# Output projection regrouped from four 256-column passes to three passes of 256, 384 and 384 columns, with the split-weight tiles and the product scratch moved to match

A Trainium2 kernel in raw Bass, reviewed for correctness before it was run.

## The reference

~~~python
import jax, jax.numpy as jnp
from jax import lax
import numpy as np
D_MODEL = 1024
BATCH = 1
SEQ = 128
DEPTH = 2
DEC_BATCH = 1
DEC_SEQ = 1024
PAST_LEN = 128
GRID_W = 64
EPS = 1e-6
N_BRANCH = 3
FN_WIDTH = D_MODEL // 4
FN_GROUPS = 4
POOL_WINDOWS = (2, 4, 8, 16)
POOL_WIDTH = D_MODEL // 4
POOL_GC = POOL_WIDTH // len(POOL_WINDOWS)
N_HEADS = 8
QK_NOPE = D_MODEL // 16
QK_ROPE = D_MODEL // 32
V_DIM = D_MODEL // 16
Q_RANK = D_MODEL // 4
KV_RANK = D_MODEL // 8
ATT_WIDTH = N_HEADS * V_DIM
ROPE_THETA = 10000.0
Q_BLOCK = 128
IN_SIZES = (FN_WIDTH, FN_WIDTH, POOL_WIDTH, POOL_WIDTH, Q_RANK, KV_RANK, QK_ROPE, ATT_WIDTH, N_BRANCH * D_MODEL)
IN_WIDTH = sum(IN_SIZES)
kernel_name = "hybrid_fourier_pool_mla_diffusion_step"
def _rmsnorm(x, g):
    xf = x.astype(jnp.float32)
    r = lax.rsqrt(jnp.mean(xf * xf, axis=-1, keepdims=True) + EPS)
    return (xf * r).astype(x.dtype) * g
def _split_cols(p):
    parts, off = [], 0
    for s in IN_SIZES:
        parts.append(p[..., off:off + s])
        off += s
    return parts
def _axial_rope(L, dtype):
    rows = L // GRID_W
    t = jnp.arange(L)
    row = jnp.repeat(jnp.arange(rows), GRID_W).astype(jnp.float32)
    col = (t % GRID_W).astype(jnp.float32)
    half = QK_ROPE // 2
    freqs = ROPE_THETA ** (-jnp.arange(0, half, 2, dtype=jnp.float32) / half)
    ar = row[:, None] * freqs
    ac = col[:, None] * freqs
    cos = jnp.concatenate([jnp.cos(ar), jnp.cos(ar), jnp.cos(ac), jnp.cos(ac)], axis=-1)
    sin = jnp.concatenate([jnp.sin(ar), jnp.sin(ar), jnp.sin(ac), jnp.sin(ac)], axis=-1)
    return cos.astype(dtype), sin.astype(dtype)
def _rot_half(x):
    h = x.shape[-1] // 2
    return jnp.concatenate([-x[..., h:], x[..., :h]], axis=-1)
def _apply_rope(x, cos, sin):
    half = QK_ROPE // 2
    rx = jnp.concatenate([_rot_half(x[..., :half]), _rot_half(x[..., half:])], axis=-1)
    return x * cos + rx * sin
def _fourier_mix(u):
    B, L, _ = u.shape
    ug = u.reshape(B, L, FN_GROUPS, FN_WIDTH // FN_GROUPS).astype(jnp.float32)
    f = jnp.fft.fft2(ug, axes=(1, 3), norm="ortho").real
    return f.reshape(B, L, FN_WIDTH).astype(u.dtype)
def _pool_mix(u, pool_w, pool_scale):
    B, L, _ = u.shape
    uf = u.astype(jnp.float32)
    cs = jnp.concatenate([jnp.zeros((B, 1, POOL_WIDTH), jnp.float32), jnp.cumsum(uf, axis=1)], axis=1)
    t = jnp.arange(L)
    outs = []
    for gi, w in enumerate(POOL_WINDOWS):
        left = w // 2
        right = w - 1 - left
        lo = jnp.clip(t - left, 0, L - 1)
        hi = jnp.clip(t + right, 0, L - 1)
        cnt = (hi - lo + 1).astype(jnp.float32)
        csg = cs[..., gi * POOL_GC:(gi + 1) * POOL_GC]
        outs.append((csg[:, hi + 1] - csg[:, lo]) / cnt[None, :, None])
    pooled = (jnp.concatenate(outs, axis=-1) - uf).astype(u.dtype)
    pg = pooled.reshape(B, L, len(POOL_WINDOWS), POOL_GC)
    mixed = jnp.einsum('blgc,gcd->blgd', pg, pool_w).reshape(B, L, POOL_WIDTH)
    return mixed * pool_scale
def _block_attention(q, k, v):
    B, Lq, H, Dq = q.shape
    nb = Lq // Q_BLOCK
    qb = q.reshape(B, nb, Q_BLOCK, H, Dq).transpose(1, 0, 2, 3, 4)
    scale = Dq ** -0.5
    def one(qblk):
        s = jnp.einsum('bqhd,bkhd->bhqk', qblk, k, preferred_element_type=jnp.float32) * scale
        p = jax.nn.softmax(s, axis=-1).astype(v.dtype)
        return jnp.einsum('bhqk,bkhd->bqhd', p, v)
    o = lax.map(one, qb)
    return o.transpose(1, 0, 2, 3, 4).reshape(B, Lq, H, v.shape[-1])
def _layer(h, mod, w, rope, ctx):
    B, L, _ = h.shape
    shift, scale, gate = jnp.split(mod, 3, axis=-1)
    xn = _rmsnorm(h, w['norm_g']) * (1.0 + scale[..., None, :]) + shift[..., None, :]
    a_in, a_z, b_in, b_z, q_lat, kv_lat, k_rope, c_z, g_all = _split_cols(xn @ w['w_in'])
    ya = (_fourier_mix(a_in) * jax.nn.silu(a_z)) @ w['w_br_a']
    yb = (_pool_mix(b_in, w['pool_w'], w['pool_scale']) * jax.nn.silu(b_z)) @ w['w_br_b']
    q = (_rmsnorm(q_lat, w['q_norm_g']) @ w['w_q_up']).reshape(B, L, N_HEADS, QK_NOPE + QK_ROPE)
    q_nope, q_rope = q[..., :QK_NOPE], q[..., QK_NOPE:]
    ckv = _rmsnorm(kv_lat, w['kv_norm_g'])
    if rope is not None:
        cos, sin = rope
        q_rope = _apply_rope(q_rope, cos[:, None, :], sin[:, None, :])
        k_rope_p = _apply_rope(k_rope, cos, sin)
    else:
        k_rope_p = k_rope
    q_full = jnp.concatenate([q_nope, q_rope], axis=-1)
    if ctx is not None:
        ckv_all = jnp.concatenate([ckv, ctx[0]], axis=1)
        kr_all = jnp.concatenate([k_rope_p, ctx[1]], axis=1)
    else:
        ckv_all, kr_all = ckv, k_rope_p
    Lk = ckv_all.shape[1]
    kv = (ckv_all @ w['w_kv_up']).reshape(B, Lk, N_HEADS, QK_NOPE + V_DIM)
    k_nope, v = kv[..., :QK_NOPE], kv[..., QK_NOPE:]
    k = jnp.concatenate([k_nope, jnp.broadcast_to(kr_all[:, :, None, :], (B, Lk, N_HEADS, QK_ROPE))], axis=-1)
    o = _block_attention(q_full, k, v).reshape(B, L, ATT_WIDTH)
    yc = (o * jax.nn.silu(c_z)) @ w['w_br_c']
    g = jax.nn.sigmoid(g_all).reshape(B, L, N_BRANCH, D_MODEL)
    y = g[:, :, 0] * ya + g[:, :, 1] * yb + g[:, :, 2] * yc
    h_new = h + gate[..., None, :] * (y @ w['w_out'])
    return h_new, ckv, k_rope
def setup_inputs(seed: int = 0) -> dict:
    key = jax.random.key(seed)
    ks = jax.random.split(key, 24)
    f32 = jnp.float32
    def nrm(k, shape, s):
        return jax.random.normal(k, shape, f32) * s
    return {
        'x_prompt': nrm(ks[0], (BATCH, SEQ, D_MODEL), 1.0),
        'x_sample': nrm(ks[1], (DEC_BATCH, DEC_SEQ, D_MODEL), 1.0),
        'cache_ckv': nrm(ks[2], (DEC_BATCH, DEPTH, PAST_LEN, KV_RANK), 1.0),
        'cache_krope': nrm(ks[3], (DEC_BATCH, DEPTH, PAST_LEN, QK_ROPE), 1.0),
        'c': nrm(ks[4], (DEC_BATCH, D_MODEL), 1.0),
        'c_ctx': nrm(ks[5], (D_MODEL,), 1.0),
        'norm_g': 1.0 + nrm(ks[6], (DEPTH, D_MODEL), 0.02),
        'w_mod': nrm(ks[7], (DEPTH, D_MODEL, 3 * D_MODEL), 0.5 * D_MODEL ** -0.5),
        'b_mod': nrm(ks[8], (DEPTH, 3 * D_MODEL), 0.01),
        'w_in': nrm(ks[9], (DEPTH, D_MODEL, IN_WIDTH), D_MODEL ** -0.5),
        'pool_w': nrm(ks[10], (DEPTH, len(POOL_WINDOWS), POOL_GC, POOL_GC), POOL_GC ** -0.5),
        'pool_scale': 1.0 + nrm(ks[11], (DEPTH, POOL_WIDTH), 0.02),
        'q_norm_g': 1.0 + nrm(ks[12], (DEPTH, Q_RANK), 0.02),
        'w_q_up': nrm(ks[13], (DEPTH, Q_RANK, N_HEADS * (QK_NOPE + QK_ROPE)), Q_RANK ** -0.5),
        'kv_norm_g': 1.0 + nrm(ks[14], (DEPTH, KV_RANK), 0.02),
        'w_kv_up': nrm(ks[15], (DEPTH, KV_RANK, N_HEADS * (QK_NOPE + V_DIM)), KV_RANK ** -0.5),
        'w_br_a': nrm(ks[16], (DEPTH, FN_WIDTH, D_MODEL), FN_WIDTH ** -0.5),
        'w_br_b': nrm(ks[17], (DEPTH, POOL_WIDTH, D_MODEL), POOL_WIDTH ** -0.5),
        'w_br_c': nrm(ks[18], (DEPTH, ATT_WIDTH, D_MODEL), ATT_WIDTH ** -0.5),
        'w_out': nrm(ks[19], (DEPTH, D_MODEL, D_MODEL), D_MODEL ** -0.5),
        'final_norm_g': 1.0 + nrm(ks[20], (D_MODEL,), 0.02),
    }
def reference(x_prompt, x_sample, cache_ckv, cache_krope, c, c_ctx, norm_g, w_mod, b_mod, w_in, pool_w,
              pool_scale, q_norm_g, w_q_up, kv_norm_g, w_kv_up, w_br_a, w_br_b, w_br_c, w_out, final_norm_g):
    rope = _axial_rope(x_sample.shape[1], x_sample.dtype)
    hp, hs = x_prompt, x_sample
    ckv_list, kr_list = [], []
    for l in range(DEPTH):
        w = {'norm_g': norm_g[l], 'w_in': w_in[l], 'pool_w': pool_w[l], 'pool_scale': pool_scale[l],
             'q_norm_g': q_norm_g[l], 'w_q_up': w_q_up[l], 'kv_norm_g': kv_norm_g[l], 'w_kv_up': w_kv_up[l],
             'w_br_a': w_br_a[l], 'w_br_b': w_br_b[l], 'w_br_c': w_br_c[l], 'w_out': w_out[l]}
        mod_ctx = jax.nn.silu(c_ctx) @ w_mod[l] + b_mod[l]
        mod_lat = jax.nn.silu(c) @ w_mod[l] + b_mod[l]
        hp, ckv_l, kr_l = _layer(hp, mod_ctx, w, None, None)
        ckv_list.append(ckv_l)
        kr_list.append(kr_l)
        hs, _, _ = _layer(hs, mod_lat, w, rope, (cache_ckv[:, l], cache_krope[:, l]))
    y_prompt = _rmsnorm(hp, final_norm_g)
    y_sample = _rmsnorm(hs, final_norm_g)
    new_ckv = jnp.stack(ckv_list, axis=1)
    new_krope = jnp.stack(kr_list, axis=1)
    return (y_prompt, y_sample, new_ckv, new_krope)
_drawn_inputs = setup_inputs
def setup_inputs(seed=0):
    import zlib
    import numpy as np
    out = dict(_drawn_inputs(seed))
    spreads = {}
    factors = {'cache_ckv': 8.0,
     'cache_krope': 8.0,
     'norm_g': 2.944,
     'b_mod': 3.979,
     'pool_scale': 8.0,
     'q_norm_g': 8.0,
     'w_q_up': 2.746,
     'kv_norm_g': 2.918,
     'final_norm_g': 2.947}
    for name, (base, spread) in spreads.items():
        noise = np.random.default_rng([zlib.crc32(name.encode()), seed]).standard_normal(out[name].shape)
        drawn = base * np.exp(spread * noise) if base else spread * noise
        out[name] = __import__('jax').numpy.asarray(drawn.astype(out[name].dtype))
    for name, factor in factors.items():
        out[name] = (out[name] * factor).astype(out[name].dtype)
    return out
~~~

## The kernel before

This version passed the check below.

Parts that the change does not touch are left out, as marked.

~~~python
import numpy as np
from concourse import mybir
from concourse.alu_op_type import AluOpType as ALU
F32 = mybir.dt.float32
F32R = mybir.dt.float32r
ACT = mybir.ActivationFunctionType
AX = mybir.AxisListType
P = 128
D = 1024
DEPTH = 2
SEQ = 128
LAT = 1024
PAST = 128
TOK = LAT + SEQ
TT = TOK // P
KF = D // P
CH = 384
NCH = TOK // CH
CT = CH // P
HEADS = 8
NOPE, ROPE, VDIM = 64, 32, 64
QR, KVR = 256, 128
KEYS = LAT + PAST + SEQ
KS = KEYS // P
EPS = 1e-6
GRID_W = 64
WINDOWS = (2, 4, 8, 16)
COL_AIN, COL_AZ, COL_BIN, COL_BZ, COL_Q, COL_KV, COL_CZ, COL_G = 0, 256, 512, 768, 1024, 1280, 1440, 1952
LATENT = QR + KVR + 32
TOK_UNITS = tuple((COL_AIN + P * i, P) for i in range(2)) + tuple((COL_Q + P * i, min(P, LATENT - P * i)) for i in range(4))
FEAT_COLS = tuple(COL_BIN + P * i for i in range(2)) + tuple(COL_AZ + P * i for i in range(2)) \
    + tuple(COL_BZ + P * i for i in range(2)) + tuple(COL_CZ + P * i for i in range(4))
PAD = 8
SAMPLE0, PROMPT0, POOLW = PAD, PAD + LAT + 2 * PAD, LAT + SEQ + 4 * PAD
KVW = 224
def make_tables():
# ... lines 37 to 69 left out
    sign = np.tile(np.r_[-np.ones(8), np.ones(8)], 2)
# ... lines 71 to 77 left out
    for g, w in enumerate(WINDOWS):
        rows = slice(64 * (g % 2), 64 * (g % 2) + 64)
        for e, (start, length) in enumerate(((0, LAT), (LAT - PAD, LAT), (0, SEQ), (SEQ - PAD, SEQ))):
            pos = start + np.arange(PAD)
            lo = np.clip(pos - w // 2, 0, length - 1)
            hi = np.clip(pos + w - 1 - w // 2, 0, length - 1)
            edge[rows, g // 2, e] = w / (hi - lo + 1.0)
    return {"seq_dft": seq_dft, "chan_dft": chan, "rope_rows": rope_rows, "q_scale": q_scale,
            "edge": edge, "ident": np.eye(P), "vec_zero": np.zeros((P, 2, P))}
def bank_plan():
# ... lines 88 to 94 left out
    for l in range(DEPTH):
        add(l, "tok", 0, 3, 2 * TT)
        add(l, "feat", 0, 6, 3 * len(FEAT_COLS))
        add(l, "turn", 0, 6, 14)
# ... lines 99 to 103 left out
        add(l, "score", 0, 5, HEADS * (3 * TT - 2))
        add(l, "mixed", 5, 1, HEADS * GROUPS)
        add(l, "gate", 0, 3, 3 * 3 * KF)
        add(l, "branch", 3, 3, 3 * 3 * KF)
        if l == 0:
            add(l, "later", 6, 2, later(GATE_ROWS)[0])
        add(l, "gbc", 6, 2, 4)
        if l == 0:
            add(l, "last", 6, 2, len(LATER) - later(GATE_ROWS)[0])
        add(l, "out", 0, 6, 4 * TT)
        if l + 1 < DEPTH:
            add(l + 1, "norm", 6, 2, NCH * KF)
    used = [0] * 8
    plan = {}
    for key, first, banks, count in phases:
        plan[key] = (first, banks, [used[first + i] for i in range(banks)])
        for i in range(banks):
            used[first + i] += len(range(i, count, banks))
    return plan
GATE_ROWS = 17
BRANCH_TILES = ((0, 2), (2, 4), (4, 8))
LATER = [(0, m) for m in range(16, 24)] + [(l, m) for l in range(1, DEPTH) for m in range(24)]
NORM_IN_OUT = {5: (0, 0, 3), 6: (0, 3, 6), 7: (0, 6, 8)}
NORM_IN_ROWS = {1: 1, 4: 2}
def later(u):
    return range(len(LATER) * u // (3 * KF), len(LATER) * (u + 1) // (3 * KF))
def later_item(n):
    n0 = later(GATE_ROWS)[0]
    return ("later", n) if n < n0 else ("last", n - n0)
TILES = HEADS * TT
GROUPS = 5
K_CHUNKS = ((0, 512), (512, 1024), (1024, 1280))
# ... lines 136 to 140 left out
STEPS = TILES + 3
PE_STEP = (("turn", 0), ("score", 0), ("mix", 0), ("turn", 1), ("score", 1), ("mix", 1),
           ("turn", 2), ("score", 2), ("mix", 2))
DVE_STEP = (("beside", 0), ("unmix", 0), ("low", 0), ("sum", 0), ("max", 0), ("low", 1),
            ("max", 1), ("low", 2))
BESIDE_STEPS = (1, 2, 3, 4, 5, 6)
# ... lines 147 to 160 left out
VALUE_PARTS = ((0, 9), (9, 10))
# ... lines 162 to 188 left out
def hybrid_step(nc, x_prompt, x_sample, cache_ckv, cache_krope, c, c_ctx, norm_g, w_mod, b_mod, w_in,
# ... lines 190 to 192 left out
    base = 16512
    class Region:
        def __init__(self, start, size):
            self.at, self.end = start, start + size
        def put(self, name, shape, dt=F32):
            t = nc.alloc_sbuf_tensor_at(name, [P] + shape, dt, offset=self.at)
            self.at += (4 * int(np.prod(shape)) + 31) // 32 * 32
            assert self.at <= self.end, name
            return t
    SZ_BR, SZ_RAW, SZ_XY, SZ_R2, SZ_WS, SZ_S = 36864, 16384, 73728, 36864, 16384, 17408
    at = base
    starts = {}
    for name, size in (("br", SZ_BR), ("ws", SZ_WS), ("raw", SZ_RAW), ("xy", SZ_XY), ("r2", SZ_R2), ("s", SZ_S)):
        starts[name] = (at, size)
        at += size
    def region(name):
        return Region(*starts[name])
    const = Region(at, 229344 - at)
    ident = const.put("ident", [P])
    kept_at = const.at
    q_scale = const.put("q_scale", [TOK])
    qtmp_at = const.at
    qtmp = const.put("q_value", [2, CH])
    r = Region(qtmp_at, 1536)
    gq_rows = r.put("gq_rows", [QR])
    gkv_rows = r.put("gkv_rows", [KVR])
    pool_mat = const.put("pool_mat", [2, P])
    r = Region(kept_at, 4 * 2 * TOK)
    XB = r.put("branch_high_ab", [2, TOK], F32R)
    const.at = r.end
    gateB = Region(kept_at, 4 * 2 * TOK).put("gate_rows", [2, D])
    rope_at = const.at
    rope = const.put("rope", [2, 8, ROPE])
    rot_tmp = const.put("rot_tmp", [8, ROPE])
    r = Region(rope_at, 3072)
    rinvT = r.put("sum_inv_rows", [2, 2 * P])
    mixed_out = r.put("mixed_out", [2 * P])
    r = Region(rope_at, 3072)
    mod_sums = r.put("mod_sums", [2, 2, P])
    mod_pair = r.put("mod_pair", [2])
# ... lines 233 to 245 left out
    partmax = const.put("partmax", [2, 4])
    partsum = const.put("partsum", [2, 4])
    rowsum = const.put("rowsum", [2])
    sum_inv = const.put("sum_inv", [2])
    BR = region("br").put("branch", [KF, TOK])
    BS = region("br").put("branch_split", [KF, TOK], F32R)
    windows = Region(starts["br"][0] + SZ_BR - 2 * 4 * POOLW, 2 * 4 * POOLW)
    winA = windows.put("winA", [POOLW])
    winB = windows.put("winB", [POOLW])
    tmpw = Region(starts["br"][0] + 32768, 4096).put("tmpw", [2, 256])
    bs = region("br").put("split_br", [4, 2, KF, P], F32R)
    wlat = Region(starts["br"][0] + 4 * 2 * 2 * KF * P, SZ_BR + SZ_WS).put("split_latent", [2, KF, LATENT], F32R)
    raw = region("raw").put("raw", [4, KF, P])
    r = region("xy")
    XH = r.put("xn_high", [KF, TOK], F32R)
    XL = r.put("xn_low", [KF, TOK], F32R)
    r = region("xy")
    qhatT = r.put("qhatT", [2, TOK])
    V = r.put("values", [KS, HEADS * VDIM])
    kT = r.put("kT", [2, 2, KEYS], F32R)
    dft_at = r.at
    qT = r.put("qT", [2, 2, TOK], F32R)
    P0 = r.put("probs0", [TOK])
    r = Region(dft_at, starts["xy"][0] + SZ_XY - dft_at)
    seq_dft = r.put("seq_dft", [9, 2 * P])
    chan_dft = r.put("chan_dft", [3, P])
    XR = r.put("spectrum", [2, 2, 6, P])
    H = region("r2").put("rows", [TT, D])
    Y = region("r2").put("merged", [KF, TOK])
    r = region("r2")
    atok = r.put("fourier_in", [TT, 256])
    qlat = r.put("qlat", [TT, QR])
    kvk = r.put("kvk", [KS, KVW])
    binp = r.put("pool_in", [2, POOLW])
    r = region("r2")
    PT = r.put("probsT", [2, 2, 9, 2 * P], F32R)
    ws = region("ws").put("split_ws", [2, 2, KF, P], F32R)
    r = region("ws")
    dft_sd = r.put("dft_sd", [8, 256])
    U = r.put("dft_u", [8, 256])
    r = region("ws")
    P1 = r.put("probs1", [TOK])
    vh = r.put("head_values", [KS, 4, VDIM], F32R)
    PTp = r.put("probsT_prompt", [2, P], F32R)
    r = region("s")
    wq_raw = r.put("wq_raw", [2, HEADS * (NOPE + ROPE)])
    wkv = r.put("wkv", [HEADS * P])
    ckvT = r.put("ckvT", [KEYS])
    wq = r.put("wq_head", [2, 2, P])
    r = region("s")
    xhat = r.put("xhat", [CT, D])
    final_at = r.at
    vtmp = r.put("xn_value", [3, CH])
    finalB = Region(final_at, 4 * D).put("final_rows", [D])
    r = region("s")
    sig = r.put("sigmoids", [3, CH])
    prod = r.put("products", [2, CH])
    wbr_at = r.at
    wbr = r.put("branch_weights", [2, 4, P])
    wbr_high = r.put("branch_weights_high", [2, 4, P], F32R)
    wbr_low = Region(wbr_at, 4 * 2 * 4 * P).put("branch_weights_low", [2, 4, P], F32R)
    r = region("ws")
    vec_rows = r.put("vec_rows", [P])
    mod_flat = r.put("mod_flat", [16, P])
    PS = nc.alloc_psum_tensor("ps", [P, 8, 512], F32)
    sems = {}
    def S(name):
        if name not in sems:
            sems[name] = nc.alloc_semaphore(name)
# ... lines 315 to 318 left out
    SMALL = 16 * 13
# ... lines 320 to 335 left out
    units = []
    unit_at = {}
    def unit(key, srcs, split, release):
        unit_at[key] = len(units)
        units.append((srcs, split, release))
    n_split = 0
    split_plan = []
    last_in = {}
    def split_unit(key, srcs, dest, release):
        nonlocal n_split
        unit(key, srcs, n_split, None)
        split_plan.append((unit_at[key], dest, last_in.get(dest)))
        last_in[dest] = release
        n_split += 1
    def wcols(w, l, c0, width=P):
        return w[l].rearrange("(k p) n -> p k n", p=P)[:, :, c0:c0 + width]
    for m in range(16):
        unit(("mod", 0, m), [(0, KF, wcols(w_mod, 0, m * P))], None, (0, "mod", m))
    for l in range(DEPTH):
        for u, (c0, width) in enumerate(TOK_UNITS):
            split_unit(("tok", l, u), [(0, KF, wcols(w_in, l, c0, width))], 2 + u if u < 2 else 4 + u,
                       (l, "tok", (TT if u < 2 else 2 * TT) - 1))
        last_in[0] = (l, "tok", 2 * TT - 1)
        for u, c0 in enumerate(FEAT_COLS):
            split_unit(("feat", l, u), [(0, KF, wcols(w_in, l, c0))], 2 + u if u < 2 else u % 2, (l, "feat", 3 * u + 2))
        for u in range(3 * KF):
            split_unit(("gate", l, u), [(0, KF, wcols(w_in, l, COL_G + (u // KF) * D + (u % KF) * P))],
                       u % 2, (l, "gate", 3 * u + 2))
            for n in (later(u) if l == 0 else ()):
                lm, m = LATER[n]
                unit(("later", n), [(0, KF, wcols(w_mod, lm, m * P))], None, (16 * (n + 1),))
        for u in range(8):
            split_unit(("out", l, u), [(0, KF, wcols(w_out, l, u * P))], (0, 1, 2, 3, 4, 5, 0, 1)[u],
                       (l, "out", (u // 2) * TT + TT - 1))
        for d in range(6, 10):
            last_in[d] = (l, "out", 4 * TT - 1)
    arrivals = [0] * 4
    arrived_at = []
    for n, (srcs, _, _) in enumerate(units):
        arrivals[n % 4] += 16 * len(srcs)
        arrived_at.append(arrivals[n % 4])
    def split_dest(d):
        if d >= 6:
            return wlat[:, :, :, P * (d - 6):min(P * (d - 5), LATENT)]
        return ws[:, d] if d < 2 else bs[:, d - 2]
    def raw_unit(n):
        return raw[:, n % 4, :, 0:units[n][0][0][2].shape[-1]]
    split_no = {u: k for k, (u, _, _) in enumerate(split_plan)}
    split_k = {key: split_no[n] for key, n in unit_at.items() if n in split_no}
    def turned_place(m, gg, part):
        h, j = divmod(m, TT)
# ... lines 387 to 394 left out
    def arrived(eng, n):
        eng.wait_ge(raw_in[n % 4], arrived_at[n])
    def load_units(sp, lo, hi):
        for n in range(lo, hi):
            srcs = units[n][0]
            if n >= 4:
                _, k, release = units[n - 4]
                if k is not None:
                    sp.wait_ge(S("split_low"), k + 1)
                elif len(release) == 1:
                    sp.wait_ge(S("mod_sum"), release[0])
# ... lines 406 to 409 left out
    def load_branch(sp, l, u):
        b3, j = divmod(u, KF)
        k0, k1 = BRANCH_TILES[b3]
        sp.dma_start(wbr[:, u % 2, 0:k1 - k0, :], wcols((w_br_a, w_br_b, w_br_c)[b3], l, j * P))\
            .then_inc(S(f"branch_in{u % 2}"), 16)
    def branch_high(k):
# ... lines 416 to 422 left out
    Y_PIECES = [(ch, j) for ch in range(NCH) for j in range(KF - 1)] + [(ch, KF - 1) for ch in range(NCH)]
# ... lines 424 to 430 left out
    def _(sp):
        sp.dma_start(ident[:], tab["ident"]).then_inc(S("ident_in"), 16)
        for row, src in ((0, b_mod[0].rearrange("(r p) -> r p", p=P)), (24, b_mod[1].rearrange("(r p) -> r p", p=P)),
# ... lines 434 to 436 left out
                         (76, c_ctx.rearrange("(r p) -> r p", p=P))):
            sp.dma_start(vec_rows[row:row + src.shape[0], :], src).then_inc(S("vec_in"), 16)
        xs = x_sample[0].rearrange("(t p) d -> p t d", p=P)
        def load_rows(t):
# ... lines 441 to 446 left out
        for dst, src in ((q_scale, "q_scale"), (edge, "edge"), (pool_mat, "vec_zero")):
            sp.dma_start(dst[:], tab[src]).then_inc(S("const_in"), 16)
        for t in range(CT, 2 * CT):
            load_rows(t)
        load_units(sp, unit_at[("tok", 0, 2)], unit_at[("tok", 0, 4)])
        for t in range(2 * CT, TT):
            load_rows(t)
        for l in range(DEPTH):
            for ch in range(NCH):
                low_done(sp, KF * ((l * NCH) + ch + 1))
                sl = slice(ch * CH, (ch + 1) * CH)
                sp.dma_start(park_hi[:, :, sl], XH[:, :, sl].bitcast(F32)).then_inc(S("parked"), 16)
                sp.dma_start(park_lo[:, :, sl], XL[:, :, sl].bitcast(F32)).then_inc(S("parked"), 16)
                if ch == 0:
                    load_units(sp, unit_at[("tok", l, 4)], unit_at[("tok", l, 5)] + 1)
            load_units(sp, unit_at[("feat", l, 0)], unit_at[("feat", l, 1)] + 1)
            sp.dma_start(gq_rows[:], q_norm_g[l:l + 1, :].broadcast_to([P, QR])).then_inc(S("small_in"), 16)
            sp.dma_start(gkv_rows[:], kv_norm_g[l:l + 1, :].broadcast_to([P, KVR])).then_inc(S("small_in"), 16)
# ... lines 465 to 470 left out
            if l:
                for dst, src in ((q_scale, "q_scale"), (pool_mat, "vec_zero")):
                    sp.dma_start(dst[:], tab[src]).then_inc(S("const_in"), 16)
            sp.wait_ge(S("const_in"), 48 + 32 * l)
            for g in range(4):
                o = 64 * (g % 2)
                sp.dma_start(pool_mat[o:o + 64, g // 2, o:o + 64], pool_w[l, g]).then_inc(S("small_in"), 16)
            load_units(sp, unit_at[("feat", l, 2)], unit_at[("feat", l, 9)] + 1)
            sp.wait_ge(S("lat_ready"), l + 1)
            sp.dma_start(new_ckv[0, l], kvk[:, 9, 0:KVR]).then_inc(S("stored"), 16)
# ... lines 481 to 484 left out
            sp.dma_start(chan_dft[:], tab["chan_dft"]).then_inc(S("dft_in"), 16)
            load_units(sp, unit_at[("gate", l, 0)], unit_at[("gate", l, 0)] + 4)
            filled(sp, l, "attn", attn[("k", HEADS - 1, 2)])
            for u in range(2):
# ... lines 489 to 493 left out
            sp.wait_ge(S("v_ready"), HEADS * (l + 1))
            back(XH, park_hi, 0, KF, "xn_back")
            back(XL, park_lo, 3, 4, "xn_back")
            filled(sp, l, "score", HEADS * (3 * TT - 2) - 1)
            back(XL, park_lo, 0, 3, "xn_back")
            back(XL, park_lo, 4, 6, "xn_back")
            filled(sp, l, "attn", attn[("t", TILES - 2, 2)])
            for ch in range(NCH):
                back(XL, park_lo, 6, KF, f"xn_back{ch}", ch)
            at_unit = unit_at[("gate", l, 0)] + 4
            for u in range(2, 3 * KF):
                if u > 2:
                    filled(sp, l, "branch", 3 * (u - 3) + 2)
                    load_branch(sp, l, u - 1)
                load_units(sp, at_unit, unit_at[("gate", l, u)] + 1)
                at_unit = max(at_unit, unit_at[("gate", l, u)] + 1)
            filled(sp, l, "branch", 3 * (3 * KF - 3) + 2)
            load_branch(sp, l, 3 * KF - 1)
            load_units(sp, at_unit, unit_at[("out", l, 3)] + 1)
            y_low_done(sp, l, NCH - 1)
            for t in range(TT):
                if l == 0:
                    src = xs[:, t, :] if t < 8 else x_prompt[0]
                else:
                    src = rows_mid[:, t, :]
                sp.dma_start(H[:, t, :], src).then_inc(S(f"rows_in{t // CT}"), 16)
            if l + 1 == DEPTH:
                sp.dma_start(finalB[:], final_norm_g.rearrange("(a d) -> a d", a=1).broadcast_to([P, D])).then_inc(S("final_in"), 16)
            hi = unit_at[("tok", l + 1, 3)] + 1 if l + 1 < DEPTH else len(units)
            load_units(sp, unit_at[("out", l, 4)], hi)
            if l + 1 < DEPTH:
                for t in range(TT):
                    sp.wait_ge(S("rows_added"), 4 * TT * l + 3 * TT + t + 1)
                    sp.dma_start(rows_mid[:, t, :], H[:, t, :]).then_inc(S(f"mid_out{t // CT}"), 16)
            else:
                ys = y_sample[0].rearrange("(t p) d -> p t d", p=P)
                for t in range(TT):
                    sp.wait_ge(S("y_rows"), t + 1)
                    sp.dma_start(ys[:, t, :] if t < 8 else y_prompt[0], H[:, t, :]).then_inc(S("y_out"), 16)
        sp.wait_ge(S("stored"), 16 * 2 * DEPTH)
        sp.wait_ge(S("y_out"), 16 * TT)
    @block.scalar
    def _(act):
        a = nc.scalar
        def split_high(key):
            k = split_k[key]
            n, dest, free_after = split_plan[k]
            arrived(act, n)
            if free_after:
                filled(act, *free_after)
            a.activation(split_dest(dest)[:, 0], raw_unit(n), ACT.Copy).then_inc(S("split_high"), 1)
        def squares(l, ch, out=xhat):
            if l and out is not xhat:
                act.wait_ge(S("rows_added"), 4 * TT * l)
            if l * NCH + ch:
                act.wait_ge(S("roots"), l * NCH + ch)
            for tt in range(CT):
                t = ch * CT + tt
                if tt and out is not xhat:
                    act.wait_ge(S("squares"), (l * NCH + ch) * CT + tt)
                if l == 0:
                    rows_arrived(act, ch, 1)
                else:
                    act.wait_ge(S("rows_added"), 4 * TT * (l - 1) + 3 * TT + t + 1)
                a.activation(out[:, tt, :] if out is xhat else out, H[:, t, :], ACT.Square, accum_out=ssq[:, tt:tt + 1])\
                    .then_inc(S("squares"), 1)
        def roots(l, ch):
            act.wait_ge(S("mean_sq"), l * NCH + ch + 1)
            a.activation(root[:], ssq[:], ACT.Sqrt).then_inc(S("roots"), 1)
        def norm_values(l, ch, f0, f1):
            for f in range(f0, f1):
                n = ch * KF + f
                b = filled(act, l, "norm", n)
# ... lines 567 to 580 left out
        roots(0, 0)
        split_high(("tok", 0, 0))
        norm_values(0, 0, 0, 4)
        split_high(("tok", 0, 1))
        norm_values(0, 0, 4, KF)
        for l in range(DEPTH):
# ... lines 587 to 591 left out
            for p in range(2):
                for t in range(TT):
                    b = filled(act, l, "tok", p * TT + t)
                    if t == 0:
                        act.wait_ge(S("xhat"), 9 * l + (9 if p else 3))
# ... lines 597 to 601 left out
                    else:
                        s = t if t < 8 else 9
                        a.activation(qlat[:, t, :], PS[:, b, 0:QR], ACT.Copy)
                        ins = a.activation(kvk[:, s, 0:LATENT - QR], PS[:, b, QR:LATENT], ACT.Copy)
                    ins.then_inc(bank_free[b], 1)
                    if p == 0 and t + 1 in NORM_IN_ROWS:
                        norm_values(l, NORM_IN_ROWS[t + 1], 0, KF)
                    if p == 0 and t in (2, 5):
                        for u in ((2, 3) if t == 2 else (4, 5)):
                            split_high(("tok", l, u))
                    if p == 1 and t in (3, 5):
                        split_high(("feat", l, t // 5))
            if l:
                act.wait_ge(S("rows_added"), 4 * TT * l)
            for u in range(10):
                if u == 1:
                    act.wait_ge(S("lat_mean"), l + 1)
                    a.activation(lat_root[:], lat_ssq[:], ACT.Sqrt).then_inc(S("lat_root"), 1)
                if 1 <= u < 9:
                    split_high(("feat", l, u + 1))
                for ch in range(NCH):
                    b = filled(act, l, "feat", 3 * u + ch)
                    if u < 2:
# ... lines 625 to 679 left out
            def lift(hh, gr):
                G = hh * GROUPS + gr
# ... lines 682 to 745 left out
            def y_high(ch, j):
# ... lines 747 to 749 left out
                if j == KF - 1:
                    act.wait_ge(S("y_sum"), 48 * l + 45 + ch + 1)
                a.activation(XH[:, j, sl], Y[:, j, sl], ACT.Copy).then_inc(S("y_high"), 1)
            for n in range(24):
                if n == KF:
# ... lines 755 to 794 left out
            else:
                for ch in range(NCH):
                    act.wait_ge(S("roots"), DEPTH * NCH + ch)
                    squares(DEPTH, ch)
                    act.wait_ge(S("mean_sq"), DEPTH * NCH + ch + 1)
                    a.activation(root[:], ssq[:], ACT.Sqrt).then_inc(S("roots"), 1)
    @block.gpsimd
    def _(pool):
        g = nc.gpsimd
        def split_low(key):
            k = split_k[key]
            n, dest, _ = split_plan[k]
            pool.wait_ge(S("split_high"), k + 1)
            d = split_dest(dest)
            g.tensor_tensor(d[:, 1], raw_unit(n), d[:, 0].bitcast(F32), ALU.subtract).then_inc(S("split_low"), 1)
        def norm_low(l, ch, f0=0, f1=KF):
            for f in range(f0 + f0 % 2, f1, 2):
# ... lines 812 to 820 left out
        for l in range(DEPTH):
# ... lines 822 to 872 left out
            def gated(hh, gr):
                own_done()
                done["gated"] += 1
                G = hh * GROUPS + gr
# ... lines 877 to 907 left out
            def merged(u, ch):
# ... lines 909 to 915 left out
                g.tensor_tensor(Y[:, u % KF, sl], Y[:, u % KF, sl], prod[:, q % 2, :], ALU.add).then_inc(S("y_sum"), 1)
            split_low(("gate", l, 0))
            split_low(("gate", l, 1))
            branch_weights_low(0)
            for u in range(24):
                if u < 23:
                    for ch in (range(NCH) if u >= KF else ()):
                        merged(u, ch)
                if u + 1 < 24:
                    branch_weights_low(u + 1)
                if u + 2 < 24:
                    split_low(("gate", l, u + 2))
            split_low(("out", l, 0))
            split_low(("out", l, 1))
            for u in (2, 3):
                split_low(("out", l, u))
            for p in range(4):
                for t in range(TT):
                    n = p * TT + t
                    if l + 1 < DEPTH and p == 3 and t in (1, 2):
                        split_low(("tok", l + 1, t - 1))
                    if t == 5 and p in (0, 1):
                        split_low(("out", l, 4 + 2 * p))
                        split_low(("out", l, 5 + 2 * p))
                    read_out(pool, l, "out", n)
                    if p == 0:
                        rows_arrived(pool, t // CT, l + 2)
                    dst = H[:, t, p * 256:(p + 1) * 256]
                    g.tensor_tensor(dst, dst, tmpw[:, n % 2, :], ALU.add).then_inc(S("rows_added"), 1)
                    if l + 1 < DEPTH and p == 3 and t in NORM_IN_OUT:
                        norm_low(l + 1, *NORM_IN_OUT[t])
    @block.vector
    def _(dve):
        v = nc.vector
        def norm_factors(l, ch):
            gch = l * NCH + ch
            dve.wait_ge(S("squares"), CT * (gch + 1))
            v.tensor_scalar(ssq[:], ssq[:], 1.0 / D, EPS, ALU.mult, ALU.add).then_inc(S("mean_sq"), 1)
            dve.wait_ge(S("roots"), gch + 1)
# ... lines 955 to 960 left out
        def final_rows(ch):
            norm_factors(DEPTH, ch)
            if ch == 0:
                dve.wait_ge(S("final_in"), 16)
            for tt in range(CT):
                t = ch * CT + tt
                v.scalar_tensor_tensor(H[:, t, :], H[:, t, :], rinv[:, tt:tt + 1], finalB[:], ALU.mult,
                                       ALU.mult).then_inc(S("y_rows"), 1)
        def norm_dve(l, ch, f0=0, f1=KF):
            for f in range(f0, f1):
                n = ch * KF + f
                read_out(dve, l, "norm", n)
                if l and f == 0:
                    filled(dve, l - 1, "out", 3 * TT + ch * CT + CT - 1)
                sl = slice(ch * CH, (ch + 1) * CH)
                v.tensor_copy(XH[:, f, sl], vtmp[:, n % 3, :]).then_inc(S("xn_high"), 1)
                if f % 2:
                    dve.wait_ge(S("xn_high"), l * NCH * KF + n + 1)
                    v.tensor_tensor(XL[:, f, sl], vtmp[:, n % 3, :], XH[:, f, sl].bitcast(F32), ALU.subtract)\
                        .then_inc(S("xn_low_odd"), 1)
        def later_modulation(n):
            l, m = LATER[n]
            b = filled(dve, 0, *later_item(n))
# ... lines 984 to 990 left out
        def mod_products(n):
            nu = unit_at[("later", n)]
            arrived(dve, nu)
            for k in range(KF):
# ... lines 995 to 1023 left out
        for l in range(DEPTH):
# ... lines 1025 to 1198 left out
            def unmix(hh, gr):
                G = hh * GROUPS + gr
# ... lines 1201 to 1229 left out
            def y_low(ch, j):
                sl = slice(ch * CH, (ch + 1) * CH)
                dve.wait_ge(S("y_high"), l * NCH * KF + Y_PIECES.index((ch, j)) + 1)
                v.tensor_tensor(XL[:, j, sl], Y[:, j, sl], XH[:, j, sl].bitcast(F32), ALU.subtract)\
                    .then_inc(S("y_low"), 1)
            def branch_tile_low(k):
# ... lines 1236 to 1238 left out
            def gated_product(u, ch):
# ... lines 1240 to 1242 left out
                if u < KF:
                    dst = Y[:, u, ch * CH:(ch + 1) * CH]
                else:
                    q = n - 3 * KF
                    if q >= 2:
                        dve.wait_ge(S("y_sum"), 48 * l + q - 1)
                    dst = prod[:, q % 2, :]
                v.tensor_tensor(dst, PS[:, b, 0:CH], sig[:, ch, :], ALU.mult).then_inc(bank_free[b], 1)
            for u in range(3 * KF):
                if l == 0:
# ... lines 1253 to 1258 left out
                if u == GATE_ROWS:
                    for n in range(4):
                        b = filled(dve, l, "gbc", n)
                        v.tensor_copy(gateB[:, n // 2, (n % 2) * 512:(n % 2) * 512 + 512], PS[:, b, :])\
                            .then_inc(bank_free[b], 1)
                if u < 3 * KF - 1:
# ... lines 1265 to 1272 left out
                read_out(dve, l, "branch", n)
                sl = slice(ch * CH, (ch + 1) * CH)
                v.tensor_tensor(Y[:, KF - 1, sl], Y[:, KF - 1, sl], prod[:, (n - 3 * KF) % 2, :], ALU.add)\
                    .then_inc(S("y_sum"), 1)
                for j in pieces:
                    y_low(2, j)
                y_low(ch, KF - 1)
            for n in range(4):
                read_out(dve, l, "gbc", n)
            for p in range(4):
                for t in range(TT):
                    n = p * TT + t
                    b = filled(dve, l, "out", n)
                    if n >= 2:
                        dve.wait_ge(S("rows_added"), 4 * TT * l + n - 1)
                    v.tensor_tensor(tmpw[:, n % 2, :], PS[:, b, 0:256], gateB[:, int(t == 8), p * 256:(p + 1) * 256],
                                    ALU.mult).then_inc(bank_free[b], 1)
                    if l + 1 < DEPTH and p == 3:
                        if t == 4:
                            norm_factors(l + 1, 0)
                            norm_rows(0)
                        if t in NORM_IN_OUT:
                            norm_dve(l + 1, *NORM_IN_OUT[t])
                    if l + 1 == DEPTH and p == 3 and t in (4, 7):
                        final_rows((t - 4) // 3)
                if l == 0 and p == 0:
                    for n in later(3 * KF - 1):
                        later_modulation(n)
                    dve.wait_ge(S("mod_ready"), len(LATER))
                    scales(1)
            if l + 1 == DEPTH:
                final_rows(2)
    @block.tensor
    def _(pe):
        mm = nc.tensor.matmul
        def three_pass(out, wh, wl, xh, xl, first, last):
            mm(out, wh, xh, start=first, stop=False)
            mm(out, wh, xl, start=False, stop=False)
            return mm(out, wl, xh, start=False, stop=last)
        def mod_item(m):
            b = pe_takes(pe, 0, "mod", m)
            nu = unit_at[("mod", 0, m)]
            arrived(pe, nu)
            for k in range(KF):
# ... lines 1317 to 1344 left out
        for l in range(DEPTH):
            for p in range(2):
                pe.wait_ge(S("split_low"), split_k[("tok", l, 5 if p else 1)] + 1)
                for t in range(TT):
                    if p == 0 and t % CT == 0:
                        low_done(pe, KF * (l * NCH + t // CT + 1))
                    b = pe_takes(pe, l, "tok", p * TT + t)
                    sl = slice(t * P, (t + 1) * P)
                    out = PS[:, b, 0:LATENT if p else 256]
                    for k in range(KF):
                        wh, wl = (wlat[:, i, k, :] if p else bs[:, 0:2, i, k, :] for i in range(2))
                        if p == 0 and t in NORM_IN_ROWS:
                            norm_turn(l, NORM_IN_ROWS[t], k, k + 1)
# ... lines 1358 to 1377 left out
            for u in range(10):
                if u == 8:
                    pool_products()
                pe.wait_ge(S("split_low"), split_k[("feat", l, u)] + 1)
                for ch in range(NCH):
                    columns("feat", l, u, ch, 3 * u + ch)
# ... lines 1384 to 1473 left out
            def mix(hh, gr, kts):
                G = hh * GROUPS + gr
# ... lines 1476 to 1522 left out
            for u in range(3 * KF):
                for n in (later(u - 1) if l == 0 and u else ()):
                    mod_rows(n)
                pe.wait_ge(S("split_low"), split_k[("gate", l, u)] + 1)
                for ch in range(NCH):
                    if u == 0:
# ... lines 1529 to 1538 left out
                    pe.wait_ge(S("br_low"), KF * l + k1)
                pe.wait_ge(S("wbr_low"), l * 3 * KF + u + 1)
                for ch in range(NCH):
                    b = pe_takes(pe, l, "branch", 3 * u + ch)
                    sl = slice(ch * CH, (ch + 1) * CH)
                    for k in range(k0, k1):
                        ins = three_pass(PS[:, b, 0:CH], wbr_high[:, u % 2, k - k0, :], wbr_low[:, u % 2, k - k0, :],
                                         branch_high(k)[:, sl], BS[:, k, sl], k == k0, k == k1 - 1)
                    ins.then_inc(bank_full[b], 1)
            for p in range(4):
                pe.wait_ge(S("split_low"), split_k[("out", l, 2 * p + 1)] + 1)
                w = (ws[:, 0:2], bs[:, 0:2], bs[:, 2:4], ws[:, 0:2])[p]
                for t in range(TT):
                    if p == 0 and t % CT == 0:
                        y_low_done(pe, l, t // CT)
                    b = pe_takes(pe, l, "out", p * TT + t)
                    sl = slice(t * P, (t + 1) * P)
                    for k in range(KF):
                        ins = three_pass(PS[:, b, 0:256], XH[:, k, sl], XL[:, k, sl], w[:, :, 0, k, :], w[:, :, 1, k, :],
                                         k == 0, k == KF - 1)
                    ins.then_inc(bank_full[b], 1)
                    if l == 0 and p == 0 and t == 2:
                        for n in later(3 * KF - 1):
                            mod_rows(n)
                    if l + 1 < DEPTH and p == 3 and t in NORM_IN_OUT:
                        norm_turn(l + 1, *NORM_IN_OUT[t])
    block_cm.__exit__(None, None, None)
_INS = ["x_prompt", "x_sample", "cache_ckv", "cache_krope", "c", "c_ctx", "norm_g", "w_mod", "b_mod", "w_in",
        "pool_w", "pool_scale", "q_norm_g", "w_q_up", "kv_norm_g", "w_kv_up", "w_br_a", "w_br_b", "w_br_c",
        "w_out", "final_norm_g"]
_OUTS = [(1, SEQ, D), (1, LAT, D), (1, DEPTH, SEQ, KVR), (1, DEPTH, SEQ, ROPE)]
def kernel(**inputs):
    import numpy as _np
    import concourse.bacc as _bacc
# ... lines 1573 to 1576 left out
    for name in _INS:
        a = _np.ascontiguousarray(inputs[name])
        arrays[f"in_{name}"] = a
        args.append(nc.dram_tensor(f"in_{name}", a.shape, _mybir.dt.from_np(a.dtype), kind="ExternalInput").ap())
    for name, a in make_tables().items():
        a = _np.ascontiguousarray(a, dtype=_np.float32)
        arrays[f"tab_{name}"] = a
        tab[name] = nc.dram_tensor(f"tab_{name}", a.shape, _mybir.dt.float32, kind="ExternalInput").ap()
    outs = [nc.dram_tensor(f"out_{i}", s, _mybir.dt.float32, kind="ExternalOutput").ap() for i, s in enumerate(_OUTS)]
    park = [nc.dram_tensor(n, s, _mybir.dt.float32).ap()
# ... lines 1587 to 1591 left out
~~~

## The change

The output projection is cut from 4×9 to 3×9 PSUM groups by widening two of its passes to 384 columns, so each stationary tile of Y serves more moving columns. To let three weight tiles form one moving operand, `bs` becomes six contiguous tiles over the end of `br` and all of `ws`, so `ws[0]` and `ws[1]` are also `bs[4]` and `bs[5]`. `tmpw` moves to the front of `br` and grows to 384 columns, and `wlat` shifts up by 4096 bytes. The release points, bank plan, `rows_added` counts and Pool split schedule are renumbered for three passes.

~~~diff
--- before.py
+++ after.py
@@ -109,9 +109,9 @@
             add(l, "later", 6, 2, later(GATE_ROWS)[0])
         add(l, "gbc", 6, 2, 4)
         if l == 0:
             add(l, "last", 6, 2, len(LATER) - later(GATE_ROWS)[0])
-        add(l, "out", 0, 6, 4 * TT)
+        add(l, "out", 0, 6, 3 * TT)
         if l + 1 < DEPTH:
             add(l + 1, "norm", 6, 2, NCH * KF)
     used = [0] * 8
     plan = {}
@@ -122,8 +122,11 @@
     return plan
 GATE_ROWS = 17
 BRANCH_TILES = ((0, 2), (2, 4), (4, 8))
 LATER = [(0, m) for m in range(16, 24)] + [(l, m) for l in range(1, DEPTH) for m in range(24)]
+OUT_COLS = ((0, 256), (256, 640), (640, 1024))
+OUT_TILES = ((4, 6), (0, 3), (3, 6))
+OUT_DEST = (0, 1, 2, 3, 4, 5, 0, 1)
 NORM_IN_OUT = {5: (0, 0, 3), 6: (0, 3, 6), 7: (0, 6, 8)}
 NORM_IN_ROWS = {1: 1, 4: 2}
 def later(u):
     return range(len(LATER) * u // (3 * KF), len(LATER) * (u + 1) // (3 * KF))
@@ -251,11 +254,11 @@
     BS = region("br").put("branch_split", [KF, TOK], F32R)
     windows = Region(starts["br"][0] + SZ_BR - 2 * 4 * POOLW, 2 * 4 * POOLW)
     winA = windows.put("winA", [POOLW])
     winB = windows.put("winB", [POOLW])
-    tmpw = Region(starts["br"][0] + 32768, 4096).put("tmpw", [2, 256])
-    bs = region("br").put("split_br", [4, 2, KF, P], F32R)
-    wlat = Region(starts["br"][0] + 4 * 2 * 2 * KF * P, SZ_BR + SZ_WS).put("split_latent", [2, KF, LATENT], F32R)
+    tmpw = Region(starts["br"][0], 4096).put("tmpw", [2, CH])
+    bs = Region(starts["br"][0] + 4096, SZ_BR + SZ_WS - 4096).put("split_br", [6, 2, KF, P], F32R)
+    wlat = Region(starts["br"][0] + 4096 + 4 * 2 * 2 * KF * P, SZ_BR + SZ_WS).put("split_latent", [2, KF, LATENT], F32R)
     raw = region("raw").put("raw", [4, KF, P])
     r = region("xy")
     XH = r.put("xn_high", [KF, TOK], F32R)
     XL = r.put("xn_low", [KF, TOK], F32R)
@@ -354,9 +357,9 @@
     for l in range(DEPTH):
         for u, (c0, width) in enumerate(TOK_UNITS):
             split_unit(("tok", l, u), [(0, KF, wcols(w_in, l, c0, width))], 2 + u if u < 2 else 4 + u,
                        (l, "tok", (TT if u < 2 else 2 * TT) - 1))
-        last_in[0] = (l, "tok", 2 * TT - 1)
+        last_in[0] = last_in[1] = (l, "tok", 2 * TT - 1)
         for u, c0 in enumerate(FEAT_COLS):
             split_unit(("feat", l, u), [(0, KF, wcols(w_in, l, c0))], 2 + u if u < 2 else u % 2, (l, "feat", 3 * u + 2))
         for u in range(3 * KF):
             split_unit(("gate", l, u), [(0, KF, wcols(w_in, l, COL_G + (u // KF) * D + (u % KF) * P))],
@@ -364,12 +367,12 @@
             for n in (later(u) if l == 0 else ()):
                 lm, m = LATER[n]
                 unit(("later", n), [(0, KF, wcols(w_mod, lm, m * P))], None, (16 * (n + 1),))
         for u in range(8):
-            split_unit(("out", l, u), [(0, KF, wcols(w_out, l, u * P))], (0, 1, 2, 3, 4, 5, 0, 1)[u],
-                       (l, "out", (u // 2) * TT + TT - 1))
+            split_unit(("out", l, u), [(0, KF, wcols(w_out, l, u * P))], OUT_DEST[u],
+                       (l, "out", (u + 1) // 3 * TT + TT - 1))
         for d in range(6, 10):
-            last_in[d] = (l, "out", 4 * TT - 1)
+            last_in[d] = (l, "out", 3 * TT - 1)
     arrivals = [0] * 4
     arrived_at = []
     for n, (srcs, _, _) in enumerate(units):
         arrivals[n % 4] += 16 * len(srcs)
@@ -508,9 +511,9 @@
                 load_units(sp, at_unit, unit_at[("gate", l, u)] + 1)
                 at_unit = max(at_unit, unit_at[("gate", l, u)] + 1)
             filled(sp, l, "branch", 3 * (3 * KF - 3) + 2)
             load_branch(sp, l, 3 * KF - 1)
-            load_units(sp, at_unit, unit_at[("out", l, 3)] + 1)
+            load_units(sp, at_unit, unit_at[("out", l, 4)] + 1)
             y_low_done(sp, l, NCH - 1)
             for t in range(TT):
                 if l == 0:
                     src = xs[:, t, :] if t < 8 else x_prompt[0]
@@ -519,12 +522,12 @@
                 sp.dma_start(H[:, t, :], src).then_inc(S(f"rows_in{t // CT}"), 16)
             if l + 1 == DEPTH:
                 sp.dma_start(finalB[:], final_norm_g.rearrange("(a d) -> a d", a=1).broadcast_to([P, D])).then_inc(S("final_in"), 16)
             hi = unit_at[("tok", l + 1, 3)] + 1 if l + 1 < DEPTH else len(units)
-            load_units(sp, unit_at[("out", l, 4)], hi)
+            load_units(sp, unit_at[("out", l, 5)], hi)
             if l + 1 < DEPTH:
                 for t in range(TT):
-                    sp.wait_ge(S("rows_added"), 4 * TT * l + 3 * TT + t + 1)
+                    sp.wait_ge(S("rows_added"), 3 * TT * l + 2 * TT + t + 1)
                     sp.dma_start(rows_mid[:, t, :], H[:, t, :]).then_inc(S(f"mid_out{t // CT}"), 16)
             else:
                 ys = y_sample[0].rearrange("(t p) d -> p t d", p=P)
                 for t in range(TT):
@@ -543,9 +546,9 @@
                 filled(act, *free_after)
             a.activation(split_dest(dest)[:, 0], raw_unit(n), ACT.Copy).then_inc(S("split_high"), 1)
         def squares(l, ch, out=xhat):
             if l and out is not xhat:
-                act.wait_ge(S("rows_added"), 4 * TT * l)
+                act.wait_ge(S("rows_added"), 3 * TT * l)
             if l * NCH + ch:
                 act.wait_ge(S("roots"), l * NCH + ch)
             for tt in range(CT):
                 t = ch * CT + tt
@@ -553,9 +556,9 @@
                     act.wait_ge(S("squares"), (l * NCH + ch) * CT + tt)
                 if l == 0:
                     rows_arrived(act, ch, 1)
                 else:
-                    act.wait_ge(S("rows_added"), 4 * TT * (l - 1) + 3 * TT + t + 1)
+                    act.wait_ge(S("rows_added"), 3 * TT * (l - 1) + 2 * TT + t + 1)
                 a.activation(out[:, tt, :] if out is xhat else out, H[:, t, :], ACT.Square, accum_out=ssq[:, tt:tt + 1])\
                     .then_inc(S("squares"), 1)
         def roots(l, ch):
             act.wait_ge(S("mean_sq"), l * NCH + ch + 1)
@@ -611,9 +614,9 @@
                             split_high(("tok", l, u))
                     if p == 1 and t in (3, 5):
                         split_high(("feat", l, t // 5))
             if l:
-                act.wait_ge(S("rows_added"), 4 * TT * l)
+                act.wait_ge(S("rows_added"), 3 * TT * l)
             for u in range(10):
                 if u == 1:
                     act.wait_ge(S("lat_mean"), l + 1)
                     a.activation(lat_root[:], lat_ssq[:], ACT.Sqrt).then_inc(S("lat_root"), 1)
@@ -928,22 +931,22 @@
             split_low(("out", l, 0))
             split_low(("out", l, 1))
             for u in (2, 3):
                 split_low(("out", l, u))
-            for p in range(4):
+            for p in range(3):
+                o0, o1 = OUT_COLS[p]
                 for t in range(TT):
                     n = p * TT + t
-                    if l + 1 < DEPTH and p == 3 and t in (1, 2):
+                    if l + 1 < DEPTH and p == 2 and t in (1, 2):
                         split_low(("tok", l + 1, t - 1))
-                    if t == 5 and p in (0, 1):
-                        split_low(("out", l, 4 + 2 * p))
-                        split_low(("out", l, 5 + 2 * p))
+                    if p < 2 and t in (1, 5):
+                        split_low(("out", l, 4 + 2 * p + t // 5))
                     read_out(pool, l, "out", n)
                     if p == 0:
                         rows_arrived(pool, t // CT, l + 2)
-                    dst = H[:, t, p * 256:(p + 1) * 256]
-                    g.tensor_tensor(dst, dst, tmpw[:, n % 2, :], ALU.add).then_inc(S("rows_added"), 1)
-                    if l + 1 < DEPTH and p == 3 and t in NORM_IN_OUT:
+                    dst = H[:, t, o0:o1]
+                    g.tensor_tensor(dst, dst, tmpw[:, n % 2, 0:o1 - o0], ALU.add).then_inc(S("rows_added"), 1)
+                    if l + 1 < DEPTH and p == 2 and t in NORM_IN_OUT:
                         norm_low(l + 1, *NORM_IN_OUT[t])
     @block.vector
     def _(dve):
         v = nc.vector
@@ -970,9 +973,9 @@
             for f in range(f0, f1):
                 n = ch * KF + f
                 read_out(dve, l, "norm", n)
                 if l and f == 0:
-                    filled(dve, l - 1, "out", 3 * TT + ch * CT + CT - 1)
+                    filled(dve, l - 1, "out", 2 * TT + ch * CT + CT - 1)
                 sl = slice(ch * CH, (ch + 1) * CH)
                 v.tensor_copy(XH[:, f, sl], vtmp[:, n % 3, :]).then_inc(S("xn_high"), 1)
                 if f % 2:
                     dve.wait_ge(S("xn_high"), l * NCH * KF + n + 1)
@@ -1278,23 +1281,24 @@
                     y_low(2, j)
                 y_low(ch, KF - 1)
             for n in range(4):
                 read_out(dve, l, "gbc", n)
-            for p in range(4):
+            for p in range(3):
+                o0, o1 = OUT_COLS[p]
                 for t in range(TT):
                     n = p * TT + t
                     b = filled(dve, l, "out", n)
                     if n >= 2:
-                        dve.wait_ge(S("rows_added"), 4 * TT * l + n - 1)
-                    v.tensor_tensor(tmpw[:, n % 2, :], PS[:, b, 0:256], gateB[:, int(t == 8), p * 256:(p + 1) * 256],
+                        dve.wait_ge(S("rows_added"), 3 * TT * l + n - 1)
+                    v.tensor_tensor(tmpw[:, n % 2, 0:o1 - o0], PS[:, b, 0:o1 - o0], gateB[:, int(t == 8), o0:o1],
                                     ALU.mult).then_inc(bank_free[b], 1)
-                    if l + 1 < DEPTH and p == 3:
+                    if l + 1 < DEPTH and p == 2:
                         if t == 4:
                             norm_factors(l + 1, 0)
                             norm_rows(0)
                         if t in NORM_IN_OUT:
                             norm_dve(l + 1, *NORM_IN_OUT[t])
-                    if l + 1 == DEPTH and p == 3 and t in (4, 7):
+                    if l + 1 == DEPTH and p == 2 and t in (4, 7):
                         final_rows((t - 4) // 3)
                 if l == 0 and p == 0:
                     for n in later(3 * KF - 1):
                         later_modulation(n)
@@ -1544,24 +1548,24 @@
                     for k in range(k0, k1):
                         ins = three_pass(PS[:, b, 0:CH], wbr_high[:, u % 2, k - k0, :], wbr_low[:, u % 2, k - k0, :],
                                          branch_high(k)[:, sl], BS[:, k, sl], k == k0, k == k1 - 1)
                     ins.then_inc(bank_full[b], 1)
-            for p in range(4):
-                pe.wait_ge(S("split_low"), split_k[("out", l, 2 * p + 1)] + 1)
-                w = (ws[:, 0:2], bs[:, 0:2], bs[:, 2:4], ws[:, 0:2])[p]
+            for p in range(3):
+                pe.wait_ge(S("split_low"), split_k[("out", l, (1, 4, 7)[p])] + 1)
+                w = bs[:, OUT_TILES[p][0]:OUT_TILES[p][1]]
                 for t in range(TT):
                     if p == 0 and t % CT == 0:
                         y_low_done(pe, l, t // CT)
                     b = pe_takes(pe, l, "out", p * TT + t)
                     sl = slice(t * P, (t + 1) * P)
                     for k in range(KF):
-                        ins = three_pass(PS[:, b, 0:256], XH[:, k, sl], XL[:, k, sl], w[:, :, 0, k, :], w[:, :, 1, k, :],
+                        ins = three_pass(PS[:, b, 0:P * w.shape[1]], XH[:, k, sl], XL[:, k, sl], w[:, :, 0, k, :], w[:, :, 1, k, :],
                                          k == 0, k == KF - 1)
                     ins.then_inc(bank_full[b], 1)
                     if l == 0 and p == 0 and t == 2:
                         for n in later(3 * KF - 1):
                             mod_rows(n)
-                    if l + 1 < DEPTH and p == 3 and t in NORM_IN_OUT:
+                    if l + 1 < DEPTH and p == 2 and t in NORM_IN_OUT:
                         norm_turn(l + 1, *NORM_IN_OUT[t])
     block_cm.__exit__(None, None, None)
 _INS = ["x_prompt", "x_sample", "cache_ckv", "cache_krope", "c", "c_ctx", "norm_g", "w_mod", "b_mod", "w_in",
         "pool_w", "pool_scale", "q_norm_g", "w_q_up", "kv_norm_g", "w_kv_up", "w_br_a", "w_br_b", "w_br_c",
~~~

## The check

The check is the build for the chip, then a run in the instruction-level simulator with its race detector on. The run must end, and the outputs must be finite and agree with the reference within bounds. The ways it can end:

A. it passes
B. a data race: two accesses to the same memory (SBUF, PSUM or DRAM) that nothing orders, a PSUM bank conflict among them
C. a semaphore race: a wait that different increments can meet, or an increment or clear that is not ordered with a wait and can change what the wait sees
D. deadlock or hang: instructions wait on each other for ever, whether the build finds the cycle, the simulator stops, or the run times out
E. NaN or inf turns up in an output or on the way
F. wrong values: finite, but they differ from the reference by more than the check allows
G. a read of memory that was never written or still holds another tile's data, or an access out of bounds
H. the build refuses the kernel: no space, an operand or instruction that the hardware rules do not allow, or a check of the builder such as low-precision accumulation
I. the chip stops the program with an error

## The review, before the run

**Layout (offsets from the start of `br`).**
- `tmpw` covers 0..3072.
- `bs` tile i covers 4096+8192i, so `bs[4]` starts at 36864, exactly `ws[0]`. `bs[5]` is `ws[1]`.
- The put needs 6·2·8·128·4 = 49152 bytes, which equals `SZ_BR + SZ_WS - 4096`.
- `wlat` covers 20480..47104: `bs[2]`, `bs[3]`, `bs[4]` and the first 2048 bytes of `bs[5]`.

**Weights against columns.** `OUT_DEST` puts units 0,1 in `bs[4:6]`, units 2,3,4 in `bs[0:3]`, and units 5,6,7 in `bs[3:6]`. This agrees with `OUT_TILES` and `OUT_COLS`. The release `(u + 1) // 3` gives passes 0,0,1,1,1,2,2,2. Units 6 and 7 reuse dests 0 and 1 only after `filled` of out 8.

**`wlat` over `ws[1]`.** This overlap is new.
- The next writer there is feat unit 3, guarded by `last_in[0] = last_in[1] = (l, "tok", 2 * TT - 1)`.
- The previous layer's out 7 is covered by `last_in[d] = (l, "out", 3 * TT - 1)`.
- In layer 0 `wlat` now covers all of `mod_flat` (ws 512..8704) instead of its first rows. All sixteen shift and scale tiles feed the normalised rows, and ACT splits these units only after reading tok groups. The old order therefore still holds.

**`tmpw` at the front of `br`.**
- It aliases BS tile 0. DVE first writes it after `filled(dve, l, "out", n)`, which follows every branch matmul in PE order.
- Reuse waits on `3 * TT * l + n - 1`, which is the Pool add of n-2.
- The next layer's tok weights start at 4096. BR tile 0 is written by ACT after `act.wait_ge(S("rows_added"), 3 * TT * l)`.

**`bs[1]` over BS tile 4 (least trusted).**
- The low half of out 3 now lies at 16384..20480. The old half stopped at 16384. BS tile 4 starts at 18432 and is read until branch unit 23.
- Pool's `split_low(("out", l, 3))` is held only by `split_high`, and the ACT line that issues it is not shown.
- If ACT waited only for branch b, this would be a race.
- `XB` has two tiles, named for a and b, and `gateB` overwrites them at unit 17. The high parts of branch c most likely sit in BS tiles 0..3, so the old placement already had to wait for the whole branch phase. This is inference, not a quoted line.
- Units 4 and 5 touched tiles 4..7 before, so their order carries over. Pool reaches unit 4 only after reading out 0.

**Feat and BR.** `bs[0:2]` holds feat 0 and 1 over BR tiles 0..4. ACT writes those tiles from feat unit 2 on, when PE has left both weights.

**Deadlock.**
- Pool's split order is 0,1,2,3, then 4 (p0 t1), 5 (p0 t5), 6 (p1 t1), 7 (p1 t5), then tok 0 and 1 (p2 t1, t2). This is creation order, as the counting waits need.
- PE waits for units 1, 4 and 7.
- Raw slots: out 4 needs `split_low` of out 0, and out 5 needs out 1. tok 0..3 need out 4..7. None depends on later work.
- At p0 t1 PE can still fill through out 8, so pass 0 does not block.

**Counts.** `rows_added` gives 27 per layer. `squares`, the `rows_mid` store, the feat wait and DVE all use 3·TT and 2·TT. SP's last wait of 27 also orders the next `gq_rows` and `q_scale` loads after the `gateB` reads. Hidden lines could keep a stale 4·TT, but every visible use is updated.

**PSUM.** 384 fp32 values fit one bank. With 27 groups on six banks, banks 0..2 get five uses and the rest four. `used` counts this, and "turn" with 14 groups already ends unevenly.

**XH overwrite.** `filled(dve, l - 1, "out", 2 * TT + ch * CT + CT - 1)` names the last pass, so the next layer's rows do not overwrite live operands.

**Shapes and numerics.** The moving operand is [P,3,128] into 384 columns, the form tok already uses with two tiles. The arithmetic and K order are unchanged.

Chances: A 0.80, B 0.08, C 0.01, D 0.04, E 0.01, F 0.03, G 0.01, H 0.02, I 0.00.

Forecast: A.

## The result

The version read memory that it had not written, or went out of bounds.

~~~text
RuntimeError: Attempt to read data for sbuf tensor split_br_85 (id: 42) accessed memory that's potentially conflicting with
  - split_ws_105 (line 201, 
~~~

## The repair

A later version passed the same check. Against the failing version:

~~~diff
--- before.py
+++ after.py
@@ -276,19 +276,18 @@
     H = region("r2").put("rows", [TT, D])
     Y = region("r2").put("merged", [KF, TOK])
     r = region("r2")
     atok = r.put("fourier_in", [TT, 256])
     qlat = r.put("qlat", [TT, QR])
     kvk = r.put("kvk", [KS, KVW])
     binp = r.put("pool_in", [2, POOLW])
     r = region("r2")
     PT = r.put("probsT", [2, 2, 9, 2 * P], F32R)
-    ws = region("ws").put("split_ws", [2, 2, KF, P], F32R)
     r = region("ws")
     dft_sd = r.put("dft_sd", [8, 256])
     U = r.put("dft_u", [8, 256])
     r = region("ws")
     P1 = r.put("probs1", [TOK])
     vh = r.put("head_values", [KS, 4, VDIM], F32R)
     PTp = r.put("probsT_prompt", [2, P], F32R)
     r = region("s")
     wq_raw = r.put("wq_raw", [2, HEADS * (NOPE + ROPE)])
@@ -374,19 +373,19 @@
             last_in[d] = (l, "out", 3 * TT - 1)
     arrivals = [0] * 4
     arrived_at = []
     for n, (srcs, _, _) in enumerate(units):
         arrivals[n % 4] += 16 * len(srcs)
         arrived_at.append(arrivals[n % 4])
     def split_dest(d):
         if d >= 6:
             return wlat[:, :, :, P * (d - 6):min(P * (d - 5), LATENT)]
-        return ws[:, d] if d < 2 else bs[:, d - 2]
+        return bs[:, 4 + d if d < 2 else d - 2]
     def raw_unit(n):
         return raw[:, n % 4, :, 0:units[n][0][0][2].shape[-1]]
     split_no = {u: k for k, (u, _, _) in enumerate(split_plan)}
     split_k = {key: split_no[n] for key, n in unit_at.items() if n in split_no}
     def turned_place(m, gg, part):
         h, j = divmod(m, TT)
         if j == 8:
             return PTp[:, part:part + 1, :]
         return PT[:, (j // 2) % 2, part, 3 * gg:3 * gg + 3, (j % 2) * P:(j % 2) * P + P]
~~~

## Which parts matter

Each of these was run through the same check:

- only the part of the repair at lines 383 to 383 (from `return ws[:, d] if d < 2 else bs[:, d - 2]`) of the failing version: passed the check

## Why

**Two handles for one piece of SBUF.** The change lets `bs` cover the last 32768 bytes of `br` and all 16384 bytes of `ws`. Counted from the start of `br`, tile i of `bs` begins at 4096 + 8192·i. So `bs[4]` begins at 36864, which is `SZ_BR` and the start of `ws`, and `bs[5]` begins at 45056. Those are the addresses of `ws[:, 0]` and `ws[:, 1]`, with the same inner shape `[2, KF, P]`. `ws` remains a separate tensor, `split_ws`, over these bytes.

**Writer.** `OUT_DEST = (0, 1, 2, 3, 4, 5, 0, 1)` sends output units 0, 1, 6 and 7 to dests 0 and 1. The change leaves `return ws[:, d] if d < 2 else bs[:, d - 2]` alone. ScalarE therefore writes the high halves through `split_ws` (`a.activation(split_dest(dest)[:, 0], ...`). GpSimd writes the low halves through it too (`g.tensor_tensor(d[:, 1], ...`).

**Reader.** TensorE used to take `w = (ws[:, 0:2], bs[:, 0:2], bs[:, 2:4], ws[:, 0:2])[p]`, so every read named the tensor that had been written. It now takes `w = bs[:, OUT_TILES[p][0]:OUT_TILES[p][1]]`, with tiles (4, 6) for pass 0 and (3, 6) for pass 2. Where these reads cover tiles 4 and 5, they name `split_br` over bytes last written as `split_ws`.

**The message.** Here the simulator refuses a matmul's read of bytes that still belong to another tensor. The message names `split_br_85` as the tensor read and `split_ws_105` as the first one in conflict. "line 201" counts out to `t = nc.alloc_sbuf_tensor_at(...)` in `put`, which is the allocation and not the failing instruction. Only `bs[4]` and `bs[5]` lie in the range of `ws`. Among the printed readers only output passes 0 and 2 touch them, and pass 0 comes first in code order. Its wait, `split_k[("out", l, (1, 4, 7)[p])] + 1`, is met properly, so the data is there and in order. What fails is ownership.

**The repair.** The line `return bs[:, 4 + d if d < 2 else d - 2]` writes dests 0 and 1 as `bs[4]` and `bs[5]`, the tensor that TensorE reads. That line alone passed the check. It moves no address, adds no wait and changes no arithmetic, so it puts right the ownership the simulator follows and corrects no wrong byte.

Deleting `ws = region("ws").put("split_ws", ...)` only clears away an unused handle. The full repair passes without `ws`, so no other reader that runs needs that name.

**Not settled.** The message is cut off after the first conflicting tensor. It names neither the instruction nor the layer.

## On a chip

Probably only the checker objects: both handles give the same addresses and inner layout, and the `split_low` wait orders the writes before the matmuls. This rests on the code and on the Trainium skill's "SBUF — State Buffer" page, which describes an operand as a start address with steps and counts, with no tensor name; no chip run is shown.

## The review in hindsight

The step that went wrong is "`OUT_DEST` puts units 0,1 in `bs[4:6]`". `OUT_DEST` gives only dest numbers 0 and 1, and the line that turns them into an operand is `return ws[:, d] if d < 2 else bs[:, d - 2]`. That line is printed with the old kernel, lies outside the diff, and names `ws`. The review had just shown that "`bs[4]` starts at 36864, exactly `ws[0]`" and let equal addresses stand for the same tensor.

The rule that the simulator refuses a matmul's read of bytes still belonging to an earlier tile was never applied to this pair. Putting two lines side by side would have shown the fault before any run: the writer in `split_dest`, and the new reader `w = bs[:, OUT_TILES[p][0]:OUT_TILES[p][1]]`. The replaced tuple pointed the same way, since it read passes 0 and 3 through `ws`, the handle their units were written through.

Most of the work went into order and counts, and G was given 0.01. The repaired version keeps the same layout and semaphores and passes with the race detector on. So the place the review trusted least, `bs[1]` over BS tile 4, drew no complaint.

## What to carry to other kernels

When a change merges two buffers or widens one allocation over another, list for each range the handle that writes it and the handle that reads it. Equal addresses and correct semaphores do not satisfy a simulator that tracks which tensor owns each byte.
Follow destination numbers through the helper that turns them into an operand, even when the diff does not touch it. Here the reader moved to the new handle, the helper kept the old one, and changing that helper line alone made the check pass.
